# A change to a kernel

A Trainium2 kernel in raw Bass. Each change is traced through the code before it is run; then its result is given, and at the end why.

## The inputs

From the reference program:

~~~python
D_MODEL = 1024
BATCH = 1
SEQ = 256
DEPTH = 2
N_MIXERS = 2
N_A = (DEPTH + 1) // N_MIXERS
N_B = DEPTH // N_MIXERS
S5_WIDTH = D_MODEL
S5_GROUP = 16
S5_GROUPS = S5_WIDTH // S5_GROUP
S5_STATE = 64
S5_CHUNK = 128
S5_DT_MIN = 1e-3
S5_DT_MAX = 1e-1
N_HEADS = 8
HEAD_DIM = D_MODEL // N_HEADS
ATTN_WIDTH = N_HEADS * HEAD_DIM
MOBA_BLOCK = 256
MOBA_TOPK = 3
Q_BLOCK = 128
ROPE_THETA = 500000.0
ROT_DIM = HEAD_DIM // 4
D_FF = 2816
MACARON_WEIGHT = 0.5
EPS = 1e-6
GRID_W = 64
HEAD_DIM_2 = 64
ROPE_THETA_2 = 10000.0
NEG_INF = -1e30
A_HEADS = 8
A_KV_HEADS = 2
B_HEADS = 8
B_BRANCHES = ((128, 1), (512, 4), (2048, 16))
NUM_BUCKETS = 32
REL_MAX_DISTANCE = 1024
C_HEADS = 16
C_Q_RANK = 256
C_KV_RANK = 128
C_NOPE_DIM = 64
C_ROPE_DIM = 32
C_V_DIM = 64
D_FF_2 = 4 * D_MODEL
A_Q_W = A_HEADS * HEAD_DIM_2
A_KV_W = A_KV_HEADS * HEAD_DIM_2
B_W = B_HEADS * HEAD_DIM_2
AB_IN_W = A_Q_W + 2 * A_KV_W + 3 * B_W
AB_OUT_IN = A_Q_W + B_W
C_QK_DIM = C_NOPE_DIM + C_ROPE_DIM
def setup_inputs(seed=0):
    out = dict(first_inputs(seed))
    for name, value in second_inputs(seed + 1).items():
        if name != "x":
            out[name + "_2"] = value
    return out
def setup_inputs(seed=0):
    import zlib
    import numpy as np
    out = dict(_drawn_inputs(seed))
    spreads = {}
    factors = {'ffn_norm': 3.06,
     'mix_norm': 4.856,
     's5_a_re': 8.0,
     'moba_q_norm': 8.0,
     'moba_k_norm': 8.0,
     'norm_mix_g_2': 7.587,
     'norm_mlp_g_2': 2.716,
     'a_q_norm_g_2': 8.0,
     'a_k_norm_g_2': 8.0,
     'rel_bias_2': 3.854,
     'c_q_norm_g_2': 8.0,
     'c_kv_norm_g_2': 8.0,
     'final_norm_g_2': 2.713}
    for name, (base, spread) in spreads.items():
        noise = np.random.default_rng([zlib.crc32(name.encode()), seed]).standard_normal(out[name].shape)
        drawn = base * np.exp(spread * noise) if base else spread * noise
        out[name] = __import__('jax').numpy.asarray(drawn.astype(out[name].dtype))
    for name, factor in factors.items():
        out[name] = (out[name] * factor).astype(out[name].dtype)
    return out
~~~

## The kernel

This version passes the check below. Parts that the changes do not touch are left out, as marked.

~~~python
from contextlib import ExitStack
import numpy as np
import concourse.bass as bass
from concourse import mybir
ALU = mybir.AluOpType
ACT = mybir.ActivationFunctionType
AX = mybir.AxisListType
F32 = mybir.dt.float32
F32R = mybir.dt.float32r
BF16 = mybir.dt.bfloat16
P = 128
T = 256
TT = T // P
D = 1024
KT = D // P
CH = 2048
EPS = 1e-6
NSLOT = 3
FFN_IT = 2816 // (2 * P)
MLP_IT = 4096 // (2 * P)
BODY = 6
# ... lines 22 to 25 left out
STAGES = [("ffn0", 3 * FFN_IT), ("s5", 12), ("ffn1", 3 * FFN_IT), ("ffn2", 3 * FFN_IT), ("moba", 16),
          ("ffn3", 3 * FFN_IT), ("ab", 13), ("mlp0", 2 * MLP_IT), ("mla", 9), ("mlp1", 2 * MLP_IT)]
FIRST = {}
N_CHUNKS = 0
for _name, _n in STAGES:
    FIRST[_name] = N_CHUNKS
    N_CHUNKS += _n
NORM_OF = {name: k for k, (name, _) in enumerate(STAGES)}
BEFORE = {}
# ... lines 35 to 41 stand in the diff
C_GAIN = 0
C_SD = C_GAIN + N_NORMS * KT
# ... lines 44 to 50 left out
def build(nc, wstream, xT, params, tgain, s5b, s5c, causal, onehot, logn, relb, out, scratch):
    ctx = ExitStack()
    sems = {}
    def S(name):
        if name not in sems:
            sems[name] = ctx.enter_context(nc.semaphore(name))
        return sems[name]
    at = [16512]
    def sb(name, shape, dt=F32, where=None):
        size = (2 if dt == BF16 else 4) * int(np.prod(shape[1:]))
        off = at[0] if where is None else where
        if where is None:
            at[0] += (size + 31) // 32 * 32
        return nc.alloc_sbuf_tensor_at(name, shape, dt, offset=off)
    with ctx:
# ... lines 66 to 72 left out
        gs = sb("gs", [P, 2, T])
        us = sb("us", [P, 2, T])
        hhi = sb("hhi", [P, 2, 2, T], F32R)
        hlo = sb("hlo", [P, 2, 2, T], F32R)
# ... lines 77 to 83 left out
        sq = sb("sq", [P, KT, T])
        hhi2 = sb("hhi2", [P, 2, T], F32R, where=sq_at + 4096)
# ... lines 86 to 93 stand in the diff
        Ec = sb("Ec", [P, NP_S5, NC])
        Es = sb("Es", [P, NP_S5, NC])
# ... lines 96 to 107 left out
        yhi = sb("yhi", [P, KT, T], F32R)
        ylo = sb("ylo", [P, KT, T], F32R)
# ... lines 110 to 117 left out
        tred = [sb(f"tred{b}", [P, TT, 4]) for b in range(2)]
        trr = [sb(f"trr{b}", [P, TT, 4]) for b in range(2)]
# ... lines 120 to 122 left out
        rs = [sb(f"rs{b}", [P, TT]) for b in range(2)]
        rinv = [sb(f"rinv{b}", [P, TT]) for b in range(2)]
        lg_at = at[0]
        lg = [sb(f"lg{b}", [P, TT, T]) for b in range(2)]
        pm = [sb(f"pm{b}", [P, TT, T]) for b in range(2)]
# ... lines 128 to 141 left out
        ps = ctx.enter_context(nc.psum_tensor("ps", [P, 8, 512], F32))
# ... lines 143 to 149 left out
        def at_iter(base, per, i):
            return base if i is None else i * per + base
# ... lines 152 to 159 left out
        def bank2(b):
            return ps[:, b, :].rearrange("p (m t) -> p m t", m=2)
        def both(v):
            return v.unsqueeze(1).to_broadcast([P, 2, T])
# ... lines 164 to 171 left out
        def row(dst, W=256, norm=None, rope=None, v=None, dup=False, rev=False):
# ... lines 173 to 176 left out
        TOK = {
# ... lines 178 to 187 left out
        for st, rows in TOK.items():
# ... lines 189 to 193 left out
        HEADS = {
            "moba": [dict(q=qT[:, i, :], k=kT[:, i, :], v=128 * i, tile=i, row=0, dv=128, scale=128 ** -0.5,
                          bias="mask") for i in range(8)],
# ... lines 197 to 202 left out
            "mla": [dict(q=qT[0:96, i, :], k=kT[0:96, i, :], v=64 * i, tile=i // 2, row=64 * (i % 2), dv=64,
                         scale=96 ** -0.5, bias=None) for i in range(16)],
        }
        for hs in HEADS.values():
            for n, hd in enumerate(hs):
                hd["n_bias"] = sum(x["bias"] is not None for x in hs[:n])
        def rope_steps(eng, chain, x, tmp, cos, sin, half):
            hn = x.shape[2]
# ... lines 211 to 228 left out
        def evacuated(st, c):
            if c["v"]:
                return S(st + "_evac"), sum(x["v"] is not None for x in TOK[st][:c["q"] + 1])
# ... lines 232 to 237 stand in the diff
                if i is not None or n >= NSLOT:
                    sp.wait_ge(S("wlo_ready"), at_iter(n - NSLOT + 1, NSLOT, i))
                src = wstream[n] if i is None else wstream[bass.ds(i * NSLOT + n, 1)].rearrange("o p c -> (o p) c")
                sp.dma_start(raw[:, slot, :], src).then_inc(S(f"raw_landed{slot}"), 16)
            sp.dma_start(par[:, :], params).then_inc(S("par_loaded"), 16)
            sp.dma_start(h[:, :, :], xT.rearrange("(k p) t -> p k t", p=P)).then_inc(S("x_loaded"), 16)
# ... lines 244 to 254 left out
        def _(pool):
            n_chain = [0]
            def chain(ins):
# ... lines 258 to 269 stand in the diff
                        continue
                    b = c["n_dst"] % 2
                    if c["norm"]:
                        hn, w, _g = c["norm"]
# ... lines 274 to 279 stand in the diff
                        cos, sin = rope(table, half)
                        x = tk[b][:, :, c0:c0 + hn * w].rearrange("p t (h d) -> p t h d", h=hn)
                        rope_steps(pool, chain, x, tsq[b][:, :, :].rearrange("p t c -> p (t c)"), cos, sin, half)
                        if c["dup"]:
                            for t in range(TT):
                                chain(pool.tensor_copy(
                                    tsq[b][:, t, :].rearrange("p (v e d) -> p v e d", v=2, e=2),
                                    tk[b][:, t, 0:128].rearrange("p (v d) -> p v d", v=2).unsqueeze(2)
                                    .to_broadcast([P, 2, 2, 64])))
                        if c["dst"][0] == "ckv":
# ... lines 290 to 298 stand in the diff
            cv = s5c.rearrange("p (r q n) -> p r q n", r=2, q=NP_S5)
            for g in range(2):
# ... lines 301 to 307 stand in the diff
            chain(pool.tensor_copy(Ec[:, :, 1], Q["e2c"]))
# ... lines 309 to 343 left out
            times_lambda(LB[:, 0, 0], LB[:, 1, 0], LB[:, 0, 1], LB[:, 1, 1], ALU.subtract, ALU.add)
            pool.wait_ge(S("c_loaded"), 64)
            chain(pool.tensor_scalar(CL[:, 1, 0], CL[:, 1, 0], -1.0, None, ALU.mult))
# ... lines 347 to 353 stand in the diff
                pool.tensor_tensor(t1[b][:, :, 0, :], t1[b][:, :, 0, :], t2[b][:, :, 1, :], ALU.add)\
                    .then_inc(S("s5_a"), 1)
                pool.tensor_tensor(t1[b][:, :, 1, :], t1[b][:, :, 1, :], t2[b][:, :, 0, :], ALU.subtract)\
                    .then_inc(S("s5_a"), 1)
                pool.wait_ge(S("s5_p"), j + 1)
                pool.tensor_tensor(p1[:, :, 0, :], p1[:, :, 0, :], p2[:, :, 1, :], ALU.subtract)\
# ... lines 360 to 376 stand in the diff
            for hd in range(8):
                dst = biasA[:, hd, :] if hd < 5 else biasB[:, hd - 5, :]
# ... lines 379 to 389 stand in the diff
                return pe.matmul(o, l, r, start=first, stop=last, skip_group_check=True)
# ... lines 391 to 394 left out
            def chunk_ready(n, i):
                pe.wait_ge(S("wlo_ready"), at_iter(n + 1, BODY, i))
            def proj(n, i, bank, operand=None, wait_k=None):
# ... lines 398 to 407 left out
                last.then_inc(S("w_used"), 1)
            def proj_tok(n, bank, W, wait_k=None):
# ... lines 410 to 418 left out
                last.then_inc(S("w_used"), 1)
            def x_wait(k_norm):
                return lambda k: (S("xlo_ready"), KT * k_norm + k + 1)
# ... lines 422 to 428 stand in the diff
                else:
                    last = mm(ps[:, 7, 0:T], ones[:, :], sq[:, 0, :], True, True)
# ... lines 431 to 434 left out
            def down(st, n, i0, i, b, final=False):
                chunk_ready(n, i)
                slot = n % NSLOT
                per = 2 if st.startswith("ffn") else 3
                pe.wait_ge(S("hidden_lo_ready"), at_iter(BEFORE[st]["hlo"] + i0 + 1, per, i))
# ... lines 440 to 445 left out
                        last.then_inc(S("acc_done"), 1)
# ... lines 447 to 453 stand in the diff
                F, k = FIRST[st], NORM_OF[st]
# ... lines 455 to 458 left out
                proj(F + 1, None, 5)
# ... lines 460 to 466 stand in the diff
                down(st, F + 3 * FFN_IT - 1, FFN_IT - 1, None, (FFN_IT - 1) % 2, final=True)
            def mlp(st):
                F, k = FIRST[st], NORM_OF[st]
# ... lines 470 to 472 left out
                stats(k)
# ... lines 474 to 480 stand in the diff
            def s5():
                F, k = FIRST["s5"], NORM_OF["s5"]
# ... lines 483 to 501 left out
                pe.wait_ge(S("s5_k0"), 4)
# ... lines 503 to 509 stand in the diff
                def drive(j):
# ... lines 511 to 548 left out
            def transposes(st, c):
# ... lines 550 to 554 left out
                src = tsq[b] if c["dup"] else tk[b]
# ... lines 556 to 582 left out
            def attention(st, o_banks):
# ... lines 584 to 590 stand in the diff
                        for t in range(TT):
                            last = pe.transpose(ps[:, 2 + s % 2, kt * T + t * P:kt * T + (t + 1) * P],
                                                pm[s % 2][:, t, kt * P:(kt + 1) * P], ident)
                    last.then_inc(S(st + "_pt"), 1)
                def pv(s):
                    hd = hs[s]
                    pe.wait_ge(S(st + "_ptc"), s + 1)
                    if hd["tile"] >= 2:
                        pe.wait_ge(S(st + "_olo"), hd["tile"] - 1)
                    o = ps[hd["row"]:hd["row"] + hd["dv"], 4 + hd["tile"] % 2, 0:T]
# ... lines 601 to 604 left out
                def scores(s):
                    hd = hs[s]
                    if s >= 2:
                        pe.wait_ge(S(st + "_exp"), 2 * (s - 1))
                    for t in range(TT):
                        last = pe.matmul(ps[:, s % 2, t * T:(t + 1) * T], hd["q"][:, t * P:(t + 1) * P], hd["k"],
                                         start=True, stop=True, skip_group_check=True)
                    last.then_inc(S(st + "_sc"), 1)
# ... lines 613 to 616 left out
                else:
# ... lines 618 to 629 stand in the diff
            def dilated_rows():
                pe.wait_ge(S("rb_loaded"), 48)
                pe.matmul(ps[0:8, 6, :], rb[:, :], oh[:, :], start=True, stop=True).then_inc(S("bvec_sum"), 1)
# ... lines 633 to 703 left out
        def _(act):
            def split_hi(n, i=None):
                slot = n % NSLOT
                act.wait_ge(S(f"raw_landed{slot}"), at_iter(16 * (n // NSLOT + 1), 16 * BODY // NSLOT, i))
                if i is not None or n >= NSLOT:
                    act.wait_ge(S("w_used"), at_iter(n - NSLOT + 1, BODY, i))
                act.copy(whi[:, slot, :], raw[:, slot, :]).then_inc(S("whi_ready"), 1)
            def x_high(k):
                if k == 0:
                    act.wait_ge(S("x_loaded"), 16)
                    act.wait_ge(S("par_loaded"), 16)
                for j in range(KT):
                    if k:
                        act.wait_ge(S("h_ready"), 4 * (k - 1) + j // 2 + 1)
                    act.activation(xhi[:, j, :], h[:, j, :], ACT.Copy, scale=gain(k, j)).then_inc(S("xhi_ready"), 1)
            def out_projection(st, F):
                for q in range(3):
# ... lines 721 to 738 stand in the diff
                act.copy(hid_hi(b), us[:, :, :]).then_inc(S("hidden_hi_ready"), 1)
            def ffn(st):
# ... lines 741 to 761 stand in the diff
                        c = F + 1 + 2 * u
                        split_hi(c + 2, i)
                        hidden(st, 1 + u, i, (1 + u) % 3, 3, F + 2 * (1 + u) - 4)
# ... lines 765 to 768 left out
            def s5_angles():
# ... lines 770 to 775 left out
                act.activation(Q["sh"], Q["r"], ACT.Sin, scale=0.5).then_inc(S("s5_sin"), 1)
            def s5():
# ... lines 778 to 783 left out
                for r in range(4):
                    rows = slice(32 * r, 32 * r + 32)
                    act.copy(K0[rows, :, 32 * r:32 * r + 32],
                             ps[rows, 4, 0:256].rearrange("p (j c) -> p j c", j=KT)).then_inc(S("s5_k0"), 1)
# ... lines 788 to 794 stand in the diff
                        .then_inc(S("s5_g"), 1)
                for b in range(4):
                    act.wait_ge(S("s5_g"), b + 1)
                    act.copy(xhi[:, 2 * b:2 * b + 2, :], sq[:, 2 * b:2 * b + 2, :]).then_inc(S("s5_ghi"), 1)
                for q in range(4):
                    split_hi(F + 4 + q + 2)
                    act.wait_ge(S("w_used"), F + 4 + q + 1)
                    if q:
                        act.wait_ge(S("s5_us"), q)
                    act.activation(gs[:, :, :], bank2(4 + q), ACT.Sigmoid).then_inc(S("s5_sig"), 1)
                    act.wait_ge(S("s5_us"), q + 1)
                    act.copy(yhi[:, 2 * q:2 * q + 2, :], us[:, :, :]).then_inc(S("s5_yhi"), 1)
                out_projection("s5", F + 8)
            def project_rows(st):
                F, k = FIRST[st], NORM_OF[st]
                waiting = []
                def evacuate(c):
# ... lines 812 to 818 stand in the diff
                            act.wait_ge(S(st + "_rowt"), n - 1)
                        for t in range(TT):
                            act.activation(tk[n % 2][:, t, 0:c["W"]], ps[:, bank, t * 256:t * 256 + c["W"]], ACT.Copy,
                                           scale=rtok[:, t:t + 1]).then_inc(S(st + "_tk"), 1)
                    if c["v"]:
                        c0, w, v0 = c["v"]
                        for t in range(TT):
# ... lines 826 to 838 stand in the diff
                    kind, i0 = c["dst"]
                    act.wait_ge(S(st + "_rowt"), n + 1)
                    if kind in "qk":
                        dst = (qT if kind == "q" else kT)[:, i0:i0 + 2, :]
# ... lines 843 to 845 left out
                        else:
                            act.copy(dst, bank2(bank)).then_inc(S(st + "_rowT"), 1)
                    elif kind == "cq":
                        act.copy(cqhi[:, :, :], bank2(bank)).then_inc(S("mla_cqhi"), 1)
                    else:
                        act.copy(ckhi[:, :], half_bank(bank, 0)).then_inc(S("mla_ckhi"), 1)
                        act.copy(kT[64:96, :, :], half_bank(bank, 1)[64:96].unsqueeze(1).to_broadcast([32, 16, T]))\
                            .then_inc(S("mla_kr"), 1)
# ... lines 854 to 862 stand in the diff
                        waiting.append(c)
                for c in waiting:
                    turned(c)
            def attention(st):
                F, hs = FIRST[st], HEADS[st]
                n = len(hs)
                for s in range(n + 3):
# ... lines 870 to 885 left out
                    if s < n:
# ... lines 887 to 890 left out
                        for t in range(TT):
                            if hd["bias"] is None:
                                src, sc = ps[:, b, t * T:(t + 1) * T], hd["scale"]
                            else:
                                src, sc = lg[b][:, t, :], 1.0
# ... lines 896 to 932 left out
            attention("ab")
            mlp("mlp0")
            project_rows("mla")
# ... lines 936 to 942 stand in the diff
            def chain(ins):
                n_chain[0] += 1
                ins.then_inc(S("dve_chain"), 1)
                dve.wait_ge(S("dve_chain"), n_chain[0])
            def split_lo(n, i=None):
                slot = n % NSLOT
                dve.wait_ge(S("whi_ready"), at_iter(n + 1, BODY, i))
                dve.tensor_tensor(wlo[:, slot, :], raw[:, slot, :], whi[:, slot, :], ALU.subtract)\
                    .then_inc(S("wlo_ready"), 1)
            def x_low(k, j):
                dve.wait_ge(S("xhi_ready"), KT * k + j + 1)
                dve.scalar_tensor_tensor(out=xlo[:, j, :], in0=h[:, j, :], scalar=gain(k, j), in1=xhi[:, j, :],
                                         op0=ALU.mult, op1=ALU.subtract).then_inc(S("xlo_ready"), 1)
            def advance(k, scale, banks, landed, before, after):
                for b in range(4):
# ... lines 958 to 960 left out
                    hb = h[:, 2 * b:2 * b + 2, :]
                    dve.scalar_tensor_tensor(out=hb, in0=bank2(banks[b]), scalar=scale, in1=hb, op0=ALU.mult,
                                             op1=ALU.add).then_inc(S("h_ready"), 1)
# ... lines 964 to 966 left out
                if k < N_NORMS - 1:
# ... lines 968 to 987 stand in the diff
                else:
                    dve.scalar_tensor_tensor(out=us[:, :, :], in0=us[:, :, :], scalar=0.0, in1=us[:, :, :],
                                             op0=ALU.max, op1=ALU.mult).then_inc(S("hidden_ready"), 1)
                dve.wait_ge(S("hidden_hi_ready"), at_iter(BEFORE[st]["hhi"] + i0 + 1, per, i))
                dve.tensor_tensor(hid_lo(b), us[:, :, :], hid_hi(b), ALU.subtract).then_inc(S("hidden_lo_ready"), 1)
            def acc_landed(st, n):
                return lambda b: (S("acc_done"), BEFORE[st]["acc"] + b + 1) if b < 3 else (S("w_used"), n)
            def ffn(st):
# ... lines 996 to 1018 stand in the diff
                        c = F + 1 + 2 * u
                        split_lo(c + 2, i)
                        hidden(st, 1 + u, i, (1 + u) % 3, 3, c)
# ... lines 1022 to 1063 left out
            def s5():
                F, k = FIRST["s5"], NORM_OF["s5"]
# ... lines 1066 to 1073 stand in the diff
                def turn_back(j):
                    b = j % 2
# ... lines 1076 to 1117 left out
                for q in range(4):
# ... lines 1119 to 1123 left out
                    dve.tensor_tensor(us[:, :, :], sq[:, t, :], gs[:, :, :], ALU.mult).then_inc(S("s5_us"), 1)
                    dve.wait_ge(S("s5_yhi"), q + 1)
                    dve.tensor_tensor(ylo[:, t, :], us[:, :, :], yhi[:, t, :], ALU.subtract).then_inc(S("s5_ylo"), 1)
                out_projection("s5", F + 8, range(4))
            def project_rows(st):
# ... lines 1129 to 1136 stand in the diff
                    b = c["n_dst"] % 2
                    if c["n_norm"] == 0 and st == "moba":
                        dve.wait_ge(S("tg_loaded"), 16)
                    dve.wait_ge(S(st + "_sq"), c["n_norm"] + 1)
                    dve.reduce_sum(tred[b][:, :, 0:hn],
# ... lines 1142 to 1148 stand in the diff
                            dve.scalar_tensor_tensor(out=x, in0=x, scalar=trr[b][:, t, hd:hd + 1], in1=tg[:, g:g + w],
                                                     op0=ALU.mult, op1=ALU.mult).then_inc(S(st + "_normed"), 1)
            def attention(st, o_banks):
# ... lines 1152 to 1170 stand in the diff
                        if s >= 2:
                            dve.wait_ge(S(st + "_exp"), 2 * (s - 1))
                        src = bank2(b)
                        if hd["bias"] is not None:
                            if hd["n_bias"] == 0:
                                dve.wait_ge(S("mask_loaded" if st == "moba" else "bias_loaded"),
                                            16 if st == "moba" else 128)
                            for t in range(TT):
                                i = hd["bias"]
                                if i == "mask":
                                    add = mask[:, t, :]
                                else:
                                    row_ = biasA[:, i, :] if i < 5 else biasB[:, i - 5, :]
                                    add = row_[:, P - P * t:P - P * t + T]
# ... lines 1185 to 1187 left out
                            dve.wait_ge(S(st + "_lg"), 2 * hd["n_bias"] + 2)
                            src = lg[b][:, :, :]
# ... lines 1190 to 1195 stand in the diff
                dve.wait_ge(S("mla_cqhi"), 1)
                dve.tensor_tensor(cqlo[:, :, :], bank2(2), cqhi[:, :, :], ALU.subtract).then_inc(S("mla_cqlo"), 1)
                dve.wait_ge(S("mla_ckhi"), 1)
                dve.wait_ge(S("mla_kr"), 1)
                dve.tensor_tensor(cklo[:, :], half_bank(3, 0), ckhi[:, :], ALU.subtract).then_inc(S("mla_cklo"), 1)
                cos, sin = rope(C_RC, 16)
                for g in range(2):
# ... lines 1203 to 1206 left out
                    dve.nop().then_inc(S("mla_qroped"), 1)
                split_lo(F + 4)
                for tt in range(TT):
                    for half in range(2):
# ... lines 1211 to 1213 left out
                        else:
# ... lines 1215 to 1220 stand in the diff
            split_lo(1)
            s5_coefficients()
            ffn("ffn0")
# ... lines 1224 to 1231 left out
            dve.tensor_tensor(bvec[:, :], ps[0:8, 6, :], lgn[:, :], ALU.add).then_inc(S("bvec_ready"), 1)
            project_rows("ab")
            attention("ab", (6, 7, 0, 1))
            mlp("mlp0")
            project_rows("mla")
# ... lines 1237 to 1244 stand in the diff
def by_feature(w, cols):
    k, n = w.shape
# ... lines 1247 to 1276 left out
def kernel(**inputs):
# ... lines 1278 to 1280 left out
    def swiglu(l, s):
# ... lines 1282 to 1335 left out
~~~

## The check

Each version is built for the chip and then run in the instruction-level simulator with its race detector on. The run must end, and the outputs must be finite and agree with the reference within bounds. A version can fail by a data race, a semaphore race, a deadlock, NaN or inf, wrong values, a read of memory that it has not written, or a refusal by the build. The simulator fills memory that was never written with NaN and refuses most reads of bytes that still belong to an earlier tile.

## Change 1, to the kernel above

~~~diff
--- before.py
+++ after.py
@@ -35,7 +35,7 @@
 _it = _swiglu = _n = 0
 for _name, _ in STAGES:
     if _name[:3] in ("ffn", "mlp"):
-        BEFORE[_name] = dict(gs=_swiglu, us=_it + _n, act=_it, hid=_it, hhi=_it, hlo=_it, acc=3 * _n)
+        BEFORE[_name] = dict(gs=_swiglu, us=_it + 1, act=_it, hid=_it, hhi=_it, hlo=_it, acc=3 * _n)
         _its = FFN_IT if _name[:3] == "ffn" else MLP_IT
         _it, _swiglu, _n = _it + _its, _swiglu + (_its if _name[:3] == "ffn" else 0), _n + 1
 N_NORMS = len(STAGES) + 1
@@ -86,8 +86,8 @@
         hlo2 = sb("hlo2", [P, 2, T], F32R, where=sq_at + 6144)
         par = sb("par", [P, C_END])
         ones = sb("ones", [P, P])
+        power = sb("power", [P, 3])
         zrow = sb("zrow", [1, 512], BF16)
-        eps = sb("eps", [P, 1])
         rstd = sb("rstd", [P, T])
         rtok = sb("rtok", [P, TT])
         base_r = at[0]
@@ -232,6 +232,9 @@
             return S(st + "_tk"), 2 * c["n_dst"] + 2
         def normed_upto(st, c):
             return sum(TT * x["norm"][0] for x in TOK[st][:c["q"] + 1] if x["norm"])
+        def mean_square(k):
+            tok = k < len(STAGES) and STAGES[k][0] in TOK
+            return (rtok[:, :], ps[:, 7, 0:TT]) if tok else (rstd[:, :], ps[:, 7, 0:T])
         @block.sync
         def _(sp):
             def load(n, i, slot):
@@ -258,12 +261,23 @@
                 n_chain[0] += 1
                 ins.then_inc(S("pool_chain"), 1)
                 pool.wait_ge(S("pool_chain"), n_chain[0])
-            def sum_squares(k):
-                pool.wait_ge(S("x_loaded" if k == 0 else "h_ready"), 16 if k == 0 else 4 * k)
-                chain(pool.tensor_tensor(sq[:, :, :], h[:, :, :], h[:, :, :], ALU.mult))
-                chain(pool.tensor_tensor(sq[:, 0:4, :], sq[:, 0:4, :], sq[:, 4:8, :], ALU.add))
-                chain(pool.tensor_tensor(sq[:, 0:2, :], sq[:, 0:2, :], sq[:, 2:4, :], ALU.add))
+            def norm_scale(k):
+                for b in range(4):
+                    if k == 0:
+                        pool.wait_ge(S("x_loaded"), 16)
+                    else:
+                        pool.wait_ge(S("h_ready"), 4 * (k - 1) + b + 1)
+                    hb = h[:, 2 * b:2 * b + 2, :]
+                    chain(pool.tensor_tensor(sq[:, 2 * b:2 * b + 2, :], hb, hb, ALU.mult))
+                    if b:
+                        chain(pool.tensor_tensor(sq[:, 0:2, :], sq[:, 0:2, :], sq[:, 2 * b:2 * b + 2, :], ALU.add))
+                    else:
+                        chain(pool.tensor_tensor(sq[:, 0, :], sq[:, 0, :], power[:, 2:3].to_broadcast([P, T]), ALU.add))
                 pool.tensor_tensor(sq[:, 0, :], sq[:, 0, :], sq[:, 1, :], ALU.add).then_inc(S("ss_summed"), 1)
+                pool.wait_ge(S("ms_copied"), k + 1)
+                r = mean_square(k)[0]
+                pool.tensor_tensor(r, r, power[:, 0:1].to_broadcast(list(r.shape)), ALU.pow)\
+                    .then_inc(S("rstd_ready"), 1)
             def token_rows(st, _):
                 for c in TOK[st]:
                     if not c["dst"]:
@@ -274,6 +288,12 @@
                         pool.wait_ge(S(st + "_tk"), 2 * c["n_dst"] + 2)
                         src = tk[b][:, :, 0:hn * w]
                         pool.tensor_tensor(tsq[b][:, :, 0:hn * w], src, src, ALU.mult).then_inc(S(st + "_sq"), 1)
+                        pool.wait_ge(S(st + "_red"), c["n_norm"] + 1)
+                        ms = tred[b][:, :, 0:hn]
+                        chain(pool.tensor_scalar(ms, ms, 1.0 / w, EPS, ALU.mult, ALU.add))
+                        pool.tensor_tensor(trr[b][:, :, 0:hn], ms,
+                                           power[:, 0:1].unsqueeze(2).to_broadcast([P, TT, hn]), ALU.pow)\
+                            .then_inc(S(st + "_root"), 1)
                     if c["rope"]:
                         c0, hn, w, table, half = c["rope"]
                         pool.wait_ge(S(st + "_normed"), normed_upto(st, c))
@@ -290,9 +310,20 @@
                             chain(pool.memset(krp[:, :, 0:64], 0.0))
                             chain(pool.tensor_copy(krp[:, :, 64:96], tk[b][:, :, 128:160]))
                         pool.nop().then_inc(S(st + "_roped"), 1)
-            pool.memset(ones[:, :], 1.0).then_inc(S("ones_set"), 1)
+            def normalise(st):
+                for s in range(len(HEADS[st])):
+                    b = s % 2
+                    pool.wait_ge(S(st + "_exp"), 2 * s + 2)
+                    chain(pool.tensor_tensor(rinv[b][:, :], rs[b][:, :], power[:, 1:2].to_broadcast([P, TT]), ALU.pow))
+                    pool.tensor_tensor(pm[b][:, :, :], pm[b][:, :, :],
+                                       rinv[b][:, :].unsqueeze(2).to_broadcast([P, TT, T]), ALU.mult)\
+                        .then_inc(S(st + "_pn"), 1)
+            pool.memset(ones[:, :], 1.0 / D).then_inc(S("ones_set"), 1)
             pool.memset(zrow[:, :], 0.0).then_inc(S("ones_set"), 1)
-            pool.memset(eps[:, :], EPS).then_inc(S("ones_set"), 1)
+            pool.memset(power[:, 2:3], EPS * D / P)
+            pool.memset(power[:, 1:2], -1.0)
+            chain(pool.memset(power[:, 0:1], -0.5))
+            norm_scale(0)
             pool.dma_start(braw[:, :, :, :], s5b.rearrange("p (r q n) -> p r q n", r=2, q=NP_S5)).then_inc(S("b_loaded"), 16)
             chain(pool.memset(LB[:, :, :, :, :], 0.0))
             chain(pool.memset(CL[:, :, :, :, :], 0.0))
@@ -301,7 +332,6 @@
                 for r in range(2):
                     pool.dma_start(CL[64 * g:64 * g + 64, r, 0, :, 16 * g:16 * g + 16], cv[64 * g:64 * g + 64, r])\
                         .then_inc(S("c_loaded"), 16)
-            sum_squares(0)
             pool.wait_ge(S("s5_coefs"), 1)
             chain(pool.memset(Ec[:, :, 0:1], 1.0))
             chain(pool.memset(Es[:, :, 0:1], 0.0))
@@ -347,7 +377,7 @@
             times_lambda(CL[:, 0, 1], CL[:, 1, 1], CL[:, 0, 0], CL[:, 1, 0], ALU.add, ALU.subtract)
             chain(pool.memset(K0[:, :, :], 0.0))
             pool.memset(K0[0:1, 0, 0:1], 0.0).then_inc(S("s5_prepared"), 1)
-            sum_squares(1)
+            norm_scale(1)
             for j in range(KT):
                 b = j % 2
                 pool.wait_ge(S("s5_t"), j + 1)
@@ -360,17 +390,18 @@
                     .then_inc(S("s5_h"), 1)
                 pool.tensor_tensor(p1[:, :, 1, :], p1[:, :, 1, :], p2[:, :, 0, :], ALU.add)\
                     .then_inc(S("s5_h"), 1)
-            sum_squares(2)
-            sum_squares(3)
+            norm_scale(2)
+            norm_scale(3)
             pool.dma_start(tg[:, :], tgain).then_inc(S("tg_loaded"), 16)
             pool.dma_start(mask[:, :, :], causal).then_inc(S("mask_loaded"), 16)
-            sum_squares(4)
+            norm_scale(4)
             token_rows("moba", pool)
-            sum_squares(5)
+            normalise("moba")
+            norm_scale(5)
             pool.dma_start(rb[:, :], relb).then_inc(S("rb_loaded"), 16)
             pool.dma_start(oh[:, :], onehot).then_inc(S("rb_loaded"), 16)
             pool.dma_start(lgn[:, :], logn).then_inc(S("rb_loaded"), 16)
-            sum_squares(6)
+            norm_scale(6)
             pool.wait_ge(S("bvec_ready"), 1)
             pool.dma_start(scratch, bvec[:, :]).then_inc(S("bvec_stored"), 16)
             pool.wait_ge(S("bvec_stored"), 16)
@@ -379,11 +410,13 @@
                 src = bass.AP(scratch.tensor, hd * 512, [[1, P], [1, 384]])
                 pool.dma_start(dst, src).then_inc(S("bias_loaded"), 16)
             token_rows("ab", pool)
-            sum_squares(7)
-            sum_squares(8)
+            normalise("ab")
+            norm_scale(7)
+            norm_scale(8)
             token_rows("mla", pool)
-            sum_squares(9)
-            sum_squares(10)
+            normalise("mla")
+            norm_scale(9)
+            norm_scale(10)
         @block.tensor
         def _(pe):
             def mm(o, l, r, first, last):
@@ -422,7 +455,7 @@
             def stats(k, tok=False):
                 pe.wait_ge(S("ss_summed"), k + 1)
                 if k == 0:
-                    pe.wait_ge(S("ones_set"), 3)
+                    pe.wait_ge(S("ones_set"), 2)
                 if tok:
                     for tt in range(TT):
                         last = mm(ps[:, 7, tt:tt + 1], sq[:, 0, tt * P:(tt + 1) * P], ones[:, 0:1], True, True)
@@ -447,7 +480,7 @@
                 last.then_inc(S("w_used"), 1)
             def start_stage(k):
                 if k == 0:
-                    pe.wait_ge(S("ones_set"), 3)
+                    pe.wait_ge(S("ones_set"), 2)
                 else:
                     pe.wait_ge(S("h_ready"), 4 * k)
             def ffn(st):
@@ -460,7 +493,7 @@
                 with pe.Fori(0, (FFN_IT - 1) // 2) as i:
                     for u in range(2):
                         b, n = (1 + u) % 2, F + 2 + 3 * u
-                        pe.wait_ge(S("up_scaled"), at_iter(BEFORE[st]["us"] + 1 + u, 2, i))
+                        pe.wait_ge(S("up_scaled"), at_iter(BEFORE[st]["us"] + u, 2, i))
                         proj(n, i, 4 + 2 * b)
                         proj(n + 1, i, 5 + 2 * b)
                         down(st, n + 2, u, i, u)
@@ -474,7 +507,7 @@
                 with pe.Fori(0, (MLP_IT - 1) // 3) as i:
                     for u in range(3):
                         n = F + 1 + 2 * u
-                        pe.wait_ge(S("up_scaled"), at_iter(BEFORE[st]["us"] + 1 + u, 3, i))
+                        pe.wait_ge(S("up_scaled"), at_iter(BEFORE[st]["us"] + u, 3, i))
                         proj(n, i, 4 + (1 + u) % 3)
                         down(st, n + 1, u, i, u)
                 down(st, F + 2 * MLP_IT - 1, MLP_IT - 1, None, (MLP_IT - 1) % 3, final=True)
@@ -503,7 +536,7 @@
                 pe.wait_ge(S("s5_bt"), 8)
                 for q in range(4):
                     if q == 3:
-                        pe.wait_ge(S("sqrt_done"), k + 1)
+                        pe.wait_ge(S("rstd_ready"), k + 1)
                     proj(F + q, None, 4 + q, wait_k=x_wait(k) if q == 0 else None)
                     if q == 0:
                         stats(k)
@@ -584,7 +617,7 @@
                 F, hs = FIRST[st], HEADS[st]
                 n = len(hs)
                 def turn(s):
-                    pe.wait_ge(S(st + "_pn"), 2 * s + 2)
+                    pe.wait_ge(S(st + "_pn"), s + 1)
                     if s >= 2:
                         pe.wait_ge(S(st + "_ptc"), s - 1)
                     for kt in range(TT):
@@ -618,12 +651,12 @@
                     pe.wait_ge(S(st + "_rowT"), sum(c["dst"] is not None for c in TOK[st]))
                     pe.wait_ge(S(st + "_evac"), sum(c["v"] is not None for c in TOK[st]))
                 for s in range(n + 3):
+                    if s < n:
+                        scores(s)
                     if 0 <= s - 2 < n:
                         turn(s - 2)
                     if 0 <= s - 3 < n:
                         pv(s - 3)
-                    if s < n:
-                        scores(s)
                 for q in range(4):
                     proj(F + len(TOK[st]) + (3 if st == "mla" else 0) + q, None, o_banks[q], operand=(yhi, ylo),
                          wait_k=(lambda k: (S(st + "_olo"), k + 1)) if q == 0 else None)
@@ -721,18 +754,14 @@
                     split_hi(F + q + 2)
                 x_high(NORM_OF[st] + 1)
                 split_hi(F + 5)
-            def root(k, tok=False):
+            def copy_mean_square(k):
                 act.wait_ge(S("ss_done"), k + 1)
-                if tok:
-                    act.activation(rtok[:, :], ps[:, 7, 0:TT], ACT.Sqrt, scale=1.0 / D, bias=eps[:, 0:1])\
-                        .then_inc(S("sqrt_done"), 1)
-                else:
-                    act.activation(rstd[:, :], ps[:, 7, 0:T], ACT.Sqrt, scale=1.0 / D, bias=eps[:, 0:1])\
-                        .then_inc(S("sqrt_done"), 1)
+                dst, src = mean_square(k)
+                act.copy(dst, src).then_inc(S("ms_copied"), 1)
+            def silu(st, i0, i):
+                act.wait_ge(S("gate_scaled"), at_iter(BEFORE[st]["gs"] + i0 + 1, 2, i))
+                act.activation(gs[:, :, :], gs[:, :, :], ACT.Silu).then_inc(S("gate_activated"), 1)
             def hidden(st, i0, i, b, per, n_old):
-                if st.startswith("ffn"):
-                    act.wait_ge(S("gate_scaled"), at_iter(BEFORE[st]["gs"] + i0 + 1, per, i))
-                    act.activation(gs[:, :, :], gs[:, :, :], ACT.Silu).then_inc(S("gate_activated"), 1)
                 act.wait_ge(S("hidden_ready"), at_iter(BEFORE[st]["hid"] + i0 + 1, per, i))
                 if n_old is not None:
                     act.wait_ge(S("w_used"), at_iter(n_old + 1, BODY, i))
@@ -741,21 +770,23 @@
                 F = FIRST[st]
                 split_hi(F + 2)
                 split_hi(F + 3)
-                root(NORM_OF[st])
+                copy_mean_square(NORM_OF[st])
+                silu(st, 0, None)
                 hidden(st, 0, None, 0, 2, None)
                 with act.Fori(0, (FFN_IT - 1) // 2) as i:
                     for u in range(2):
                         c = F + 2 + 3 * u
                         split_hi(c + 2, i)
                         split_hi(c + 3, i)
+                        silu(st, 1 + u, i)
+                        hidden(st, 1 + u, i, (1 + u) % 2, 2, F + 3 * (1 + u) - 2)
                         split_hi(c + 4, i)
-                        hidden(st, 1 + u, i, (1 + u) % 2, 2, F + 3 * (1 + u) - 2)
                 x_high(NORM_OF[st] + 1)
                 split_hi(F + 3 * FFN_IT + 1)
             def mlp(st):
                 F = FIRST[st]
                 split_hi(F + 2)
-                root(NORM_OF[st])
+                copy_mean_square(NORM_OF[st])
                 hidden(st, 0, None, 0, 3, None)
                 with act.Fori(0, (MLP_IT - 1) // 3) as i:
                     for u in range(3):
@@ -788,7 +819,7 @@
                 for q in range(4):
                     split_hi(F + 2 + q)
                     if q == 0:
-                        root(k)
+                        copy_mean_square(k)
                 for b in range(4):
                     act.wait_ge(S("s5_yd"), 2 * b + 2)
                     act.activation(sq[:, 2 * b:2 * b + 2, :], sq[:, 2 * b:2 * b + 2, :], ACT.Gelu_apprx_tanh)\
@@ -812,7 +843,7 @@
                     q, bank = c["q"], 4 + c["q"] % 3
                     act.wait_ge(S("w_used"), F + q + 1)
                     if q == 0:
-                        act.wait_ge(S(st + "_rstd"), 1)
+                        act.wait_ge(S("rstd_ready"), k + 1)
                     if c["dst"]:
                         n = c["n_dst"]
                         if n >= 2:
@@ -826,13 +857,6 @@
                             last = act.activation(vtok[:, t, v0:v0 + w], ps[:, bank, t * 256 + c0:t * 256 + c0 + w],
                                                   ACT.Copy, scale=rtok[:, t:t + 1])
                         last.then_inc(S(st + "_evac"), 1)
-                def roots(c):
-                    if c["norm"]:
-                        hn, w, _g = c["norm"]
-                        b = c["n_dst"] % 2
-                        act.wait_ge(S(st + "_red"), c["n_norm"] + 1)
-                        act.activation(trr[b][:, :, 0:hn], tred[b][:, :, 0:hn], ACT.Sqrt, scale=1.0 / w,
-                                       bias=eps[:, 0:1]).then_inc(S(st + "_root"), 1)
                 def turned(c):
                     n = c["n_dst"]
                     bank = 2 + n % 2
@@ -854,9 +878,8 @@
                 for q, c in enumerate(TOK[st]):
                     split_hi(F + q + 2)
                     if q == 0:
-                        root(k, tok=True)
+                        copy_mean_square(k)
                     evacuate(c)
-                    roots(c)
                     if len(waiting) == 2:
                         turned(waiting.pop(0))
                     if c["dst"]:
@@ -936,7 +959,7 @@
             mla_up()
             attention("mla")
             mlp("mlp1")
-            root(10)
+            copy_mean_square(10)
         @block.vector
         def _(dve):
             n_chain = [0]
@@ -968,20 +991,20 @@
                     x_low(k, 6)
                     x_low(k, 7)
                     after()
-            def inverse_root(k, what, sem):
-                dve.wait_ge(S("sqrt_done"), k + 1)
-                dve.reciprocal(what, what).then_inc(sem, 1)
+            def gate(st, i0, i, b, n_gate):
+                dve.wait_ge(S("w_used"), at_iter(n_gate + 1, BODY, i))
+                if i0 > 0:
+                    dve.wait_ge(S("hidden_ready"), at_iter(BEFORE[st]["hid"] + i0, 2, i))
+                dve.tensor_tensor(gs[:, :, :], bank2(4 + 2 * b), both(rstd[:, :]), ALU.mult)\
+                    .then_inc(S("gate_scaled"), 1)
             def hidden(st, i0, i, b, per, n_up):
                 dve.wait_ge(S("w_used"), at_iter(n_up + 1, BODY, i))
                 swiglu = st.startswith("ffn")
                 if i0 > 0:
                     dve.wait_ge(S("hidden_lo_ready"), at_iter(BEFORE[st]["hlo"] + i0, per, i))
-                if swiglu:
-                    dve.tensor_tensor(gs[:, :, :], bank2(4 + 2 * b), both(rstd[:, :]), ALU.mult)\
-                        .then_inc(S("gate_scaled"), 1)
                 dve.tensor_tensor(us[:, :, :], bank2(5 + 2 * b if swiglu else 4 + b), both(rstd[:, :]), ALU.mult)\
                     .then_inc(S("up_scaled"), 1)
-                dve.wait_ge(S("up_scaled"), at_iter(BEFORE[st]["us"] + i0 + 2, per, i))
+                dve.wait_ge(S("up_scaled"), at_iter(BEFORE[st]["us"] + i0 + 1, per, i))
                 if swiglu:
                     dve.wait_ge(S("gate_activated"), at_iter(BEFORE[st]["gs"] + i0 + 1, per, i))
                     dve.tensor_tensor(us[:, :, :], us[:, :, :], gs[:, :, :], ALU.mult).then_inc(S("hidden_ready"), 1)
@@ -996,23 +1019,23 @@
                 F, k = FIRST[st], NORM_OF[st]
                 split_lo(F + 2)
                 split_lo(F + 3)
-                inverse_root(k, rstd[:, :], S("up_scaled"))
-                dve.wait_ge(S("up_scaled"), BEFORE[st]["us"] + 1)
+                dve.wait_ge(S("rstd_ready"), k + 1)
+                gate(st, 0, None, 0, F)
                 hidden(st, 0, None, 0, 2, F + 1)
                 with dve.Fori(0, (FFN_IT - 1) // 2) as i:
                     for u in range(2):
                         c = F + 2 + 3 * u
                         split_lo(c + 2, i)
+                        gate(st, 1 + u, i, (1 + u) % 2, c)
                         split_lo(c + 3, i)
+                        hidden(st, 1 + u, i, (1 + u) % 2, 2, c + 1)
                         split_lo(c + 4, i)
-                        hidden(st, 1 + u, i, (1 + u) % 2, 2, c + 1)
                 n = F + 3 * FFN_IT
                 advance(k + 1, 0.5, range(4), acc_landed(st, n), lambda b: None, lambda: split_lo(n + 1))
             def mlp(st):
                 F, k = FIRST[st], NORM_OF[st]
                 split_lo(F + 2)
-                inverse_root(k, rstd[:, :], S("up_scaled"))
-                dve.wait_ge(S("up_scaled"), BEFORE[st]["us"] + 1)
+                dve.wait_ge(S("rstd_ready"), k + 1)
                 hidden(st, 0, None, 0, 3, F)
                 with dve.Fori(0, (MLP_IT - 1) // 3) as i:
                     for u in range(3):
@@ -1066,8 +1089,7 @@
                 for q in range(4):
                     split_lo(F + 2 + q)
                     if q == 0:
-                        inverse_root(k, rstd[:, :], S("s5_rstd"))
-                        dve.wait_ge(S("s5_rstd"), 1)
+                        dve.wait_ge(S("rstd_ready"), k + 1)
                     dve.wait_ge(S("w_used"), F + q + 1)
                     dve.tensor_tensor(sq[:, 2 * q:2 * q + 2, :], bank2(4 + q), both(rstd[:, :]), ALU.mult)\
                         .then_inc(S("s5_u"), 1)
@@ -1129,8 +1151,6 @@
                 F, k = FIRST[st], NORM_OF[st]
                 for q, c in enumerate(TOK[st]):
                     split_lo(F + q + 2)
-                    if q == 0:
-                        inverse_root(k, rtok[:, :], S(st + "_rstd"))
                     if not c["norm"]:
                         continue
                     hn, w, g = c["norm"]
@@ -1142,7 +1162,6 @@
                                    tsq[b][:, :, 0:hn * w].rearrange("p t (h d) -> p t h d", h=hn), AX.X)\
                         .then_inc(S(st + "_red"), 1)
                     dve.wait_ge(S(st + "_root"), c["n_norm"] + 1)
-                    chain(dve.reciprocal(trr[b][:, :, 0:hn], trr[b][:, :, 0:hn]))
                     for t in range(TT):
                         for hd in range(hn):
                             x = tk[b][:, t, hd * w:(hd + 1) * w]
@@ -1152,19 +1171,6 @@
                 F, hs = FIRST[st], HEADS[st]
                 n = len(hs)
                 for s in range(n + 3):
-                    if 0 <= s - 1 < n:
-                        m = s - 1
-                        b = m % 2
-                        dve.wait_ge(S(st + "_exp"), 2 * m + 2)
-                        chain(dve.reciprocal(rinv[b][:, :], rs[b][:, :]))
-                        for t in range(TT):
-                            dve.tensor_scalar(pm[b][:, t, :], pm[b][:, t, :], rinv[b][:, t:t + 1], None, ALU.mult)\
-                                .then_inc(S(st + "_pn"), 1)
-                    if 0 <= s - 3 < n and hs[s - 3]["row"] + hs[s - 3]["dv"] == P:
-                        tile = hs[s - 3]["tile"]
-                        dve.wait_ge(S(st + "_ohi"), tile + 1)
-                        dve.tensor_tensor(ylo[:, tile, :], ps[:, 4 + tile % 2, 0:T], yhi[:, tile, :], ALU.subtract)\
-                            .then_inc(S(st + "_olo"), 1)
                     if s < n:
                         b, hd = s % 2, hs[s]
                         dve.wait_ge(S(st + "_sc"), s + 1)
@@ -1190,6 +1196,11 @@
                         chain(dve.reduce_max(mx[b][:, :], src, AX.X))
                         dve.tensor_scalar(nmx[b][:, :], mx[b][:, :], -hd["scale"] if hd["bias"] is None else -1.0,
                                           None, ALU.mult).then_inc(S(st + "_nmx"), 1)
+                    if 0 <= s - 3 < n and hs[s - 3]["row"] + hs[s - 3]["dv"] == P:
+                        tile = hs[s - 3]["tile"]
+                        dve.wait_ge(S(st + "_ohi"), tile + 1)
+                        dve.tensor_tensor(ylo[:, tile, :], ps[:, 4 + tile % 2, 0:T], yhi[:, tile, :], ALU.subtract)\
+                            .then_inc(S(st + "_olo"), 1)
                 out_projection(st, F + len(TOK[st]) + (3 if st == "mla" else 0), o_banks)
             def mla_up():
                 F = FIRST["mla"] + 2
@@ -1215,6 +1226,7 @@
                             dve.wait_ge(S("w_used"), F + 3)
                         dve.tensor_copy(vtok[:, tt, 512 * half:512 * half + 512], ps[:, 4 + m, :])\
                             .then_inc(S("mla_vc"), 1)
+            dve.nop().then_inc(S("up_scaled"), 1)
             for j in range(KT):
                 x_low(0, j)
             split_lo(0)
@@ -1237,8 +1249,7 @@
             mla_up()
             attention("mla", (6, 7, 0, 1))
             mlp("mlp1")
-            inverse_root(10, rstd[:, :], S("final_rstd"))
-            dve.wait_ge(S("final_rstd"), 1)
+            dve.wait_ge(S("rstd_ready"), N_NORMS)
             for j in range(KT):
                 dve.scalar_tensor_tensor(out=h[:, j, :], in0=h[:, j, :], scalar=gain(10, j), in1=rstd[:, :],
                                          op0=ALU.mult, op1=ALU.mult).then_inc(S("out_ready"), 1)
~~~

### Trace

1. Hunks in order.
- `BEFORE`: `us` becomes `_it + 1`.
- Allocation: `power` [P,3] replaces `eps`.
- `mean_square(k)` pairs rtok or rstd with its part of PSUM bank 7.
- Pool: `sum_squares` becomes `norm_scale`, per pair of h tiles, which then waits on `ms_copied`, applies pow -0.5 and increments `rstd_ready`. `token_rows` gains the pow on tred/trr. `normalise` takes the rs/rinv/pm work. `ones` becomes 1/D. The first norm moves ahead of the braw and C loads.
- PE: `ones_set` 2. `up_scaled` waits drop by one term. s5's bank-7 wait names `rstd_ready`. `_pn` counts s+1. Scores move ahead of turn.
- ACT: `root` becomes `copy_mean_square`; Silu moves to `silu`; `roots` is removed; the loop's `hidden` comes before the third split.
- DVE: `inverse_root` is removed, `gate` is split from `hidden`, the attention reciprocals are removed, ylo comes later, and `dve.nop()` increments `up_scaled` once.

2. Constants. `power[:, 2:3]` holds EPS·D/P and is added to sq[:,0] on 128 partitions. The sum times 1/D gives EPS, so bank 7 holds mean square plus EPS. The three `power` memsets precede one chained wait on the same Pool queue. Each Q7 core takes its own partitions of instruction N before N+1, and an instruction completes when all eight cores do, so the third memset's completion covers the first two. All three columns are written before use.

3. sq reuse. `norm_scale(k)` now starts on `h_ready` 4(k-1)+1 rather than 4k. hhi2 and hlo2 lie over sq[:,4:8]. For mlp, h_ready follows the final down on PE (b=0, since 15 % 3 = 0), and the hhi2 reader was it 14, earlier on PE. TensorE matmuls complete in program order, so those reads are over. After s5, the DVE reads of sq precede `out_projection` on DVE.

4. Does Pool deadlock at `norm_scale(0)`, which now blocks on `ms_copied` before the braw load? ACT in ffn0 issues split_hi(2), split_hi(3), then the copy. These need w_used 1, from proj(0), fed by split_lo(0), which DVE issues before `s5_coefficients`. Whether the omitted DVE or ACT coefficient code waits for `b_loaded` is not printed; no printed line closes a cycle.

5. Counts of `up_scaled`. Before: each stage's reciprocal added one, so the ffn0 values ran 1 (reciprocal), 2 (it 0), 3 (it 1). Now nop gives 1, it 0 gives 2, it 1 gives 3. DVE waits `us + i0 + 1` = 2 at i0=0 in ffn0: consistent. For ffn1, `_it` = 11, so `us` = 12, the value already standing when ffn0 ends (1+11). The count is right, but its meaning at stage start has changed.

6. What does PE's loop wait protect? `pe.wait_ge(S("up_scaled"), at_iter(BEFORE[st]["us"] + u, 2, i))` precedes `proj(n, i, 4 + 2 * b)` and `proj(n + 1, i, 5 + 2 * b)`.
- i=0, u=0: b=1, banks 6 and 7, value us (1 in ffn0).
- i=0, u=1: b=0, banks 4 and 5, value 2: it 0 has scaled its up bank, and its gate read came earlier on DVE.
- i=2, u=0: it 5, banks 6 and 7, value 5: it 3 done.
- Last, i=4, u=1: it 10, banks 4 and 5, value 10: it 8 done.
So bank reuse between iterations holds in the middle and at the end. The first trip is different, since bank 7 also holds the stats result: `mm(ps[:, 7, 0:T], ones[:, :], sq[:, 0, :], True, True)`.

7. Who reads that stats result, and what holds proj(F+3) back until then? ACT reads it in `act.copy(dst, src).then_inc(S("ms_copied"), 1)` after `ss_done`. Previously the first trip's value us+1 needed the DVE reciprocal, which waited on `sqrt_done`, hence on ACT's read of bank 7. Now value 1 is met by `dve.nop().then_inc(S("up_scaled"), 1)` at kernel start; in later ffn stages it is met by the previous hidden stage's last increment. That order is gone.

8. Does another wait restore it? `chunk_ready(F+3)` needs wlo_ready F+4. DVE issues split_lo(F+2) and split_lo(F+3) before `dve.wait_ge(S("rstd_ready"), k + 1)`, so they do not depend on the norm. whi_ready F+4 comes from ACT's split_hi(F+3), which stands before `copy_mean_square` on ACT. The raw load of F+3 waits only for wlo_ready F+1, and split_hi(F+3) for w_used F+1. PE's lines 455 to 458 and the body of proj are left out, but they are unchanged context, so they cannot name the new `ms_copied` or `rstd_ready`. s5 shows the needed guard in explicit form, `pe.wait_ge(S("rstd_ready"), k + 1)` at q == 3, before bank 7; ffn has none.

9. Does the clash touch the same bytes? proj(F+3) writes bank 7 as the up product of it 1, while the copy reads ps[:,7,0:T] on all partitions. The Trainium skill's PSUM page says TensorE writing a bank and quadrant while ScalarE reads it is a collision that hardware does not arbitrate, so nothing orders the pair. mlp uses banks 4 + (1+u)%3, that is 4 to 6, so only the ffn stages are exposed, beginning with ffn0.

10. Remaining ffn order. `gate` overwrites gs only after `hidden_ready` hid+i0, the prior us·gs product. `silu` waits gate_scaled, and DVE's product waits gate_activated. ACT's n_old for it 1+u is F+3(1+u)-2, the down chunk of two iterations earlier. ACT's split_hi(c+3) needs w_used c+1, from proj(c), whose weights were split a trip before. No cycle appears.

11. Attention. `_pn` s+1 matches one increment per head. Pool waits `_exp` 2s+2 for rs and both halves of pm. The next head's chained wait completes the previous pm multiply before rinv[b] is reused. scores(s) uses banks 0 and 1, turn uses 2 and 3; scores still waits `_exp` 2(s-1). ACT's guards on rewriting pm are partly omitted. tred/trr are chained in `token_rows`, and evacuation waits `rstd_ready`. The Trainium skill does not say whether Pool takes pow.

12. Weighing. The missing order in steps 6 to 9 exists on every schedule from the first ffn trip, and no printed line closes it. Wrong values in rstd could follow if PE wins, but an unordered access pair on bank 7 would be reported first. Step 4's omitted lines and pow on Pool are lesser doubts. The forecast is a data race on PSUM bank 7 between PE's proj(F+3) and ACT's mean-square copy.

Verdict before the run: it fails with a data race (chance of passing: 8 in 100).

### Result

The version failed with a data race.

~~~text
PsumBankConflict: PSUM bank conflict (core 0): PE WRITE(ps) and the earlier Activation READ(ps) both use PSUM bank 7, partitions 0-31, and nothing orders them: the earlier instruction is Activation instruction #17 and engine PE is only synchronized with Activation instructions through #16.
Prior Instruction I-7479 : ACT TensorCopy wait:S[ss_done]>=1 out=[dt.float32@rstd_73_set:[[256, 128], [1, 256]]] in=[dt.float32@ps_set+3584:[[4096, 128], [1, 256]]]  update:S[ms_copied]++1
Current Instruction I-1254 :  PE Matmult wait:S[wlo_ready]>=R[PE_tmp_1251] out=[dt.float32@ps_set+3584:[[4096, 128], [1, 256]]] in=[dt.float32r@xhi_53_set:[[2048, 128], [1, 256]], dt.float32r@whi_50_set:[[6144, 128], [1, 128]]] start_tensor_calc=True stop_tensor_calc=False tile_size=(128, 128) tile_position=(0, 0) 
~~~

## Trying a fix

Steps 6 to 9 name this fault: Activation instruction #17 is `copy_mean_square` reading bank 7 (offset 3584), and I-1254 is `proj(n + 1, i, 5 + 2 * b)` at i=0, u=0, writing it. The `up_scaled` wait there no longer covers the norm. PE needs `ms_copied` k+1 before the loop.

~~~diff
--- before.py
+++ after.py
@@ -491,4 +491,5 @@
                 stats(k)
                 proj(F + 1, None, 5)
+                pe.wait_ge(S("ms_copied"), k + 1)
                 with pe.Fori(0, (FFN_IT - 1) // 2) as i:
                     for u in range(2):
~~~

Each norm adds one to `ms_copied`, so k + 1 covers this stage's copy before any bank 7 projection, in all four ffn stages. The copy needs the statistics, likely issued in the left-out lines before `proj(F + 1, None, 5)`, and chunk F+3's high split, which needs only `w_used` F+1; no cycle follows. The mlp stages stay in banks 4 to 6. Left are faults this one hid: pow on Pool, the reordered attention, and guards in left-out lines. Chance of passing: 82 in 100.

The patched version passed the check.

The run confirms that the patched version passes the check; it was not run on a chip. The patch cures the fault. It gives up overlap of `proj(F + 2)`, into bank 6, with the copy; a wait between the loop's two `proj` calls would hold only the second. The forecast's "needs only `w_used` F+1" is false: `split_hi` also waits on `raw_landed`. The forecast calls the place of `stats` only likely, but the patch's own context lines print `stats(k)` just before `proj(F + 1, None, 5)`.

## Why change 1 failed

One engine's PSUM write and another's read of the same bank and quadrant must be ordered; the run's message and the Trainium skill's PSUM page both say so. Before the change, the first trip's `up_scaled` value came from the reciprocal after `sqrt_done`, which stood for ACT's read. The page adds that colliding reads mostly return wrong data, so a chip is exposed too (not run).

The trace in hindsight. The forecast was right, and steps 6 to 9 decided it. Step 10 is false for the first trip: "the down chunk of two iterations earlier". At i=0, u=0 the chunk is F+1, it 0's up chunk; the description holds from it 2 on (F+4, then F+7). Its "split a trip before" fails at u=1: chunk c is F+5 there at i=0, and it is split at u=0 of the same trip. Step 3's "`h_ready` follows the final down" is too strong: the increment that starts `norm_scale` needs only the first of that down's three `acc_done` increments. The reads of it 14 come earlier on PE, so its conclusion stands. Step 8 leaves out that `split_hi` also waits on `raw_landed`, which does not depend on the norm either. In step 11 only the scaling of `tred` is chained; the pow into `trr` increments `_root`, on which DVE waits. Step 4 rested on left-out coefficient lines; the patched version keeps `norm_scale(0)` before the loads and passes, so that order does not deadlock there. Step 11's doubt about pow on Pool is settled for the build and simulator only. Its omitted ACT guards on pm are untouched by the patch and passed too.

To carry over. When the increment that a PSUM bank's reuse wait counts moves or changes producer, recount what the first trip's value proves about every earlier reader of that bank, here ACT's read of the stats result.
